# A change to a kernel

A Trainium2 kernel in raw Bass. Each change is traced through the code before it is run; then its result is given, and at the end why.

## The inputs

From the reference program:

~~~python
D_MODEL = 2048
BATCH = 1
SEQ = 128
DEPTH = 2
DEC_BATCH = 1
DEC_SEQ = 128
PAST_LEN = 128
GRID_W = 64
HEAD_DIM = 128
H_A = 6
H_B = 6
KV_B = 2
REP_B = H_B // KV_B
G_C = 4
C_GROUP = 128
W_A = H_A * HEAD_DIM
W_B = H_B * HEAD_DIM
W_C = G_C * C_GROUP
MIX_WIDTH = W_A + W_B + W_C
NA_ROWS = 8
NA_COLS = 16
WIN = 128
BLK = 128
CHUNK = 128
D_FF = -(-8 * D_MODEL // (3 * 256)) * 256
N_MOD = 6
ROPE_BASE = 10000.0
NORM_EPS = 1e-6
ATTN_SCALE = HEAD_DIM ** -0.5
Q_A = 0
K_A = Q_A + W_A
V_A = K_A + W_A
Q_B = V_A + W_A
K_B = Q_B + W_B
V_B = K_B + KV_B * HEAD_DIM
U_C = V_B + KV_B * HEAD_DIM
V_C = U_C + W_C
IN_WIDTH = V_C + W_C
kernel_name = 'hybrid_prefix_diffusion_step'
_drawn_inputs = setup_inputs
def setup_inputs(seed: int = 0) -> dict:
    key = jax.random.key(seed)
    ks = jax.random.split(key, 26)
    def nrm(k, shape, s):
        return jax.random.normal(k, shape, jnp.float32) * s
    D = D_MODEL
    return {
        'x_prompt': nrm(ks[0], (BATCH, SEQ, D), 1.0),
        'x_sample': nrm(ks[1], (DEC_BATCH, DEC_SEQ, D), 1.0),
        'cache_a_k': nrm(ks[2], (DEC_BATCH, DEPTH, H_A, PAST_LEN, HEAD_DIM), 1.0),
        'cache_a_v': nrm(ks[3], (DEC_BATCH, DEPTH, H_A, PAST_LEN, HEAD_DIM), 1.0),
        'cache_b_k': nrm(ks[4], (DEC_BATCH, DEPTH, KV_B, PAST_LEN, HEAD_DIM), 1.0),
        'cache_b_v': nrm(ks[5], (DEC_BATCH, DEPTH, KV_B, PAST_LEN, HEAD_DIM), 1.0),
        'c': nrm(ks[6], (DEC_BATCH, D), 1.0),
        'c_ctx': nrm(ks[7], (D,), 1.0),
        'mod_w': nrm(ks[8], (DEPTH, D, N_MOD * D), 0.5 * D ** -0.5),
        'mod_b': nrm(ks[9], (DEPTH, N_MOD * D), 0.02),
        'norm_mix_pre': 1.0 + nrm(ks[10], (DEPTH, D), 0.05),
        'norm_mix_post': 1.0 + nrm(ks[11], (DEPTH, D), 0.05),
        'norm_ffn_pre': 1.0 + nrm(ks[12], (DEPTH, D), 0.05),
        'norm_ffn_post': 1.0 + nrm(ks[13], (DEPTH, D), 0.05),
        'w_in': nrm(ks[14], (DEPTH, D, IN_WIDTH), D ** -0.5),
        'w_out': nrm(ks[15], (DEPTH, MIX_WIDTH, D), MIX_WIDTH ** -0.5),
        'rpb_a': nrm(ks[16], (DEPTH, H_A, 2 * NA_ROWS - 1, 2 * NA_COLS - 1), 0.3),
        'sink_b': nrm(ks[17], (DEPTH, KV_B, REP_B), 1.0),
        'gmlp_ln_g': 1.0 + nrm(ks[18], (DEPTH, W_C), 0.05),
        'gmlp_ln_b': nrm(ks[19], (DEPTH, W_C), 0.02),
        'gmlp_w': nrm(ks[20], (DEPTH, G_C, CHUNK, CHUNK), CHUNK ** -0.5),
        'gmlp_b': 1.0 + nrm(ks[21], (DEPTH, G_C, CHUNK), 0.1),
        'w_gate': nrm(ks[22], (DEPTH, D, D_FF), D ** -0.5),
        'w_up': nrm(ks[23], (DEPTH, D, D_FF), D ** -0.5),
        'w_down': nrm(ks[24], (DEPTH, D_FF, D), D_FF ** -0.5),
    }
def setup_inputs(seed=0):
    import zlib
    import numpy as np
    out = dict(_drawn_inputs(seed))
    spreads = {}
    factors = {'norm_mix_post': 2.707,
     'norm_ffn_post': 2.92,
     'rpb_a': 5.05,
     'sink_b': 8.0,
     'gmlp_ln_g': 4.256,
     'gmlp_ln_b': 8.0,
     'cache_b_k': 2.89}
    for name, (base, spread) in spreads.items():
        noise = np.random.default_rng([zlib.crc32(name.encode()), seed]).standard_normal(out[name].shape)
        drawn = base * np.exp(spread * noise) if base else spread * noise
        out[name] = __import__('jax').numpy.asarray(drawn.astype(out[name].dtype))
    for name, factor in factors.items():
        out[name] = (out[name] * factor).astype(out[name].dtype)
    return out
~~~

## The kernel

This version passes the check below. Parts that the changes do not touch are left out, as marked.

~~~python
from contextlib import ExitStack
import numpy as np
import concourse.bass as bass
from concourse import mybir
F32 = mybir.dt.float32
F32R = mybir.dt.float32r
ALU = mybir.AluOpType
ACT = mybir.ActivationFunctionType
AX_X = mybir.AxisListType.X
P = 128
D = 2048
KD = D // P
DEPTH = 2
CH = 512
ND = D // CH
NH = 6
KVB = 2
GC = 4
W_IN = 4608
W_INC = W_IN // CH
Q_A, K_A, V_A, Q_B, K_B, V_B, U_C, V_C = 0, 768, 1536, 2304, 3072, 3328, 3584, 4096
FF = 5632
FFC = FF // CH
GROUPS = [(0, 4), (4, 4), (8, 3)]
NMODC = 6 * D // CH
SCALE = float(P) ** -0.5
EPS = 1e-6
NEG = -1e30
GRID = 64
KB = 2
UNIT = KD // KB
RING = 4
LEAD = 4
IN_ONE = {1: range(0, 4), 5: range(4, 8)}
IN_FIRST, IN_SECOND = {3: range(0, 4)}, {3: range(4, 8)}
# ... lines 36 to 41 stand in the diff
LAST_TURN, GATE_TURN = 2, 4
def turn_order(l, which):
    if l == which == 0:
        return [(s, b) for b in range(ND) for s in range(2)]
# ... lines 46 to 51 left out
OUT_MODS = [{q: (h // 2, range(4 * (h % 2), 4 * (h % 2) + 4)) for h, q in enumerate((3, 6, 9, 12, 16, 18, 21, 24))},
            {2: (-1, range(4, 8))}]
OUT_FETCH = [{q + 3 + h: (mi, js[2 * h:2 * h + 2]) for q, (mi, js) in mods.items() if q > 3 for h in range(2)}
# ... lines 55 to 86 left out
def apart(m, j):
    h = 2 * m + j // 4
    for v in MOD_PE:
        if h in apart_halves(v):
            return v // 6, apart_halves(v).index(h)
    return None
# ... lines 93 to 98 stand in the diff
                - 4 * sum(a < h for w in MOD_PE for a in apart_halves(w)))
    return MOD_INIT * UNIT + MPIECES * (v - 2) + i - 4 * sum(len(apart_halves(w)) for w in MOD_PE if w < v)
def pe_pieces():
# ... lines 102 to 116 stand in the diff
    s += [("turn_ck", 0), ("turn_ck", 1), ("score", 0), ("burst", 1), ("top", 0), ("exp", 0), ("bias",), ("sinks",), ("turn", 1, 2)]
    s += [("turn_ws",), ("score", 1), ("top", 1), ("turn", 1, 4), ("turn", 1, 1), ("turn", 1, 3), ("exp", 1), ("soft", 0)]
    s += [("turn", 1, 0), ("turn_p", 0), ("burst", 2), ("soft", 1), ("mix", 0), ("norm_v", 0), ("keep", 0), ("turn_p", 1)]
# ... lines 120 to 124 left out
def att_burst(l, i):
    m, h = divmod(ATT_BURST[l] + i, 2)
    return m, range(4 * h, 4 * h + 4)
BANKS_OF = {"top": "score", "exp": "score", "keep": "mix", "lift": "gate_c", "keep_c": "turn_c"}
# ... lines 129 to 147 stand in the diff
    return [range(0, 4), range(4, 6)] if n < 2 else [range(0, 2), range(2, 4), range(4, 6)]
class Plan:
    def __init__(self):
        self.unit, self.mod, self.use = 0, 0, dict.fromkeys(BANKS, 0)
        self.fills, self.fill = dict.fromkeys(BANKS, 0), {}
        self.at = {}
# ... lines 154 to 156 left out
        self.take("X0")
        self.mods(MOD_INIT)
        for l in range(DEPTH):
            self.pre(l, 0)
# ... lines 161 to 168 stand in the diff
            self.unit += ND
            self.takes(["A0", "A1", "B0", "B1"], ND // 2)
            self.mods(MOD_OUT[l])
            self.pre(l, 1)
            for g, (_, n) in enumerate(GROUPS):
# ... lines 174 to 182 left out
        self.at[key] = (self.unit, self.mod, dict(self.use))
# ... lines 184 to 186 left out
    def takes(self, banks, n):
        for b in banks:
            self.use[b] += n
            if b in ("X0", "X1", "T"):
                self.fills[b] += n
# ... lines 192 to 230 left out
def build_program(nc, a):
    plan = Plan()
    TOTAL = plan.unit * UNIT
    xin = [a["x_prompt"][0], a["x_sample"][0]]
# ... lines 235 to 237 left out
    with ExitStack() as ctx:
        def sem(name):
            return ctx.enter_context(nc.semaphore(name))
        def sb(name, shape, dt=F32, at=ctx):
            return at.enter_context(nc.sbuf_tensor(name, shape, dt))
        bank = {b: ctx.enter_context(nc.psum_tensor(f"bank_{b}", [P, CH], F32)) for b in BANKS}
        sb("to_1024", [P, 224])
        raw = sb("raw", [P, RING, KB, CH])
        mraw = sb("mraw", [P, RING, KB, CH])
# ... lines 247 to 251 left out
        xt_hi = sb("xt_hi", [P, KD, 2 * P], F32R)
        with ExitStack() as until_mix:
            gate_ffn = sb("gate_ffn", [P, 2, D], F32, until_mix)
        xt_lo = sb("xt_lo", [P, KD, 2 * P], F32R)
# ... lines 256 to 266 left out
        hid = sb("hid", [P, 2, CH], F32, ffn)
        sil = sb("sil", [P, 2, CH], F32, ffn)
        xtmp = sb("xtmp", [P, 2, 2, 4, P], F32, ffn)
# ... lines 270 to 272 left out
        qkt = sb("qkt", [P, 20, P])
        cv = sb("cv", [P, NH + KVB, P])
        ckt = sb("ckt", [P, NH + KVB, P])
        bias = sb("bias", [P, NH, P])
# ... lines 277 to 283 left out
        vcols = sb("vcols", [P, 4 * P])
        silu_c = sb("silu_c", [P, 2, KD])
        cond = sb("cond", [P, KD * 2 + 32])
        ones_row = sb("ones_row", [P, 2, 32])
        mrow = sb("mrow", [P, CH])
        modt = sb("modt", [P, DEPTH * NMODC * 8])
        shift = sb("shift", [P, KD, 2])
        scal = sb("scal", [P, KD, 2])
# ... lines 292 to 315 left out
        PADW = 2 * GRID - 1
        rpb_pad = nc.dram_tensor("rpb_pad", [DEPTH * NH * 3, PADW], F32, kind="Internal").ap()
        rpb_rows = nc.dram_tensor("rpb_rows", [GRID, DEPTH * NH * 3, PADW], F32, kind="Internal").ap()
        gate_rows = nc.dram_tensor("gate_rows", [DEPTH * 2, 2 * KD, P], F32, kind="Internal").ap()
        filled = {b: sem(f"filled_{b}") for b in BANKS}
# ... lines 321 to 327 stand in the diff
        acc_read = sem("acc_read")
        ones_ready = sem("ones_ready")
        hi_ready = sem("hi_ready")
# ... lines 331 to 334 left out
        x_loaded = sem("x_loaded")
# ... lines 336 to 340 left out
        silu_ready = sem("silu_ready")
# ... lines 342 to 345 left out
        mrow_ready = sem("mrow_ready")
        xt_ready = sem("xt_ready")
        vec_ready = sem("vec_ready")
# ... lines 349 to 381 left out
        def place_free(engine, g):
            if g in EXTRA:
                if EXTRA[g] in ((1, 2), (1, 3)):
                    engine.wait_ge(acc_read, MOD_DVE.index(8) + 1)
            elif g >= RING:
                engine.wait_ge(w_used, last_use(g) + 1)
# ... lines 388 to 390 left out
        def mod_b(l, v):
            c = P * (1 + l) + v * KD
            return vcols[:, c:c + KD].unsqueeze(2).broadcast_to([P, KD, 2])
        def mod_t(l, v):
            c = (l * 6 + v) * KD * 2
# ... lines 396 to 421 stand in the diff
            early = (hi, 6 * 2 * P), (lo, 6 * 2 * P)
            late = (z[:, 1, :], Q_A), (z[:, 1, :], Q_B)
# ... lines 424 to 435 stand in the diff
        def sq_count(l, which):
            return 8 + 16 * edge_of(l, which)
# ... lines 438 to 451 stand in the diff
                    i = q - ring_piece(v=v)
                    if 0 <= i < MPIECES:
                        return sp.wait_ge(acc_step, dve_op(v, i, 1) + 1)
                sp.wait_ge(mod_used, PE_AT[q] + 1)
            def mod_piece(q, lv, k, n):
                src = a["mod_w"][lv, k * P:(k + 1) * P, n:n + KB * CH].rearrange("p (t n) -> p t n", n=CH)
                mod_room(q)
                sp.dma_start(mraw[:, q % RING], src).then_inc(mraw_landed[q % RING], 16)
            def apart_piece(m, j, k, col):
                l, n = apart(m, j)
                if n == 0:
                    sp.wait_ge(w_used, (plan.at[(l, "win")][0] + W_INC) * UNIT if l else QUARTER * ND)
                else:
                    sp.wait_ge(mod_used, 4 * (apart_halves(vector_of(m))[0] + 1))
                    for step, banks in plan.at[(l, "attention")]:
                        if step[0] == "turn" and step[1] == 1:
                            sp.wait_ge(filled[banks[0][0]], plan.fill[banks[0]])
                src = a["mod_w"][l, k * P:(k + 1) * P, col:col + KB * CH].rearrange("p (t n) -> p t n", n=CH)
                sp.dma_start(apart_place(n, j), src).then_inc(apart_landed[j % 4], 16)
            def piece(u, ph, src):
                if not (isinstance(u, int) and u * UNIT + ph < RING):
                    sp.wait_ge(lo_ready, u * UNIT + (ph - RING + 1))
                sp.dma_start(raw[:, ph % RING], src.rearrange("(t p) n -> p t n", p=P)).then_inc(
                    raw_landed[ph % RING], 16)
                if u * UNIT + ph in MOD_FETCH:
                    v, i = MOD_FETCH[u * UNIT + ph]
                    mod_piece(ring_piece(v=v, i=i), v // 6, i % KD, v % 6 * D + i // KD * KB * CH)
            def chunk(u, w, row0, col, pieces=UNIT, ph=0):
                for j in range(pieces):
                    piece(u, ph + j, w[row0 + j * KB * P:row0 + (j + 1) * KB * P, bass.ds(col, CH)])
            def mod_chunk(m, l, js=range(UNIT), col=None):
# ... lines 483 to 493 stand in the diff
                            apart_piece(m, j, ND * (m % ND) + j // 2, v * D + j % 2 * KB * CH)
                            continue
                        mod_piece(q, lv, ND * (m % ND) + j // 2, v * D + j % 2 * KB * CH)
            def both(u, w, col, m=0, l=0, behind={}, js=range(UNIT)):
# ... lines 498 to 503 left out
            def both_rest(u, w, col, m, l):
                for j in range(LEAD):
                    mod_chunk(m, l, LOAD_FIRST.get(j, []))
                both(u, w, col, m, l, LOAD_FIRST, range(LEAD, UNIT))
# ... lines 508 to 518 stand in the diff
                    m, js = START_FETCH[q]
                    mod_chunk(m, 0, js, start_chunk(m))
            for q in range(ND * QUARTER, ND * QUARTER + LEAD + 1):
                if q in START_FETCH:
                    m, js = START_FETCH[q]
                    mod_chunk(m, 0, js)
            for l in range(DEPTH):
                if l:
                    u, _, _ = plan.at[(l, "win")]
# ... lines 528 to 531 left out
                u, m, _ = plan.at[(l, "out")]
                w = a["w_out"][l]
                for i in range(7):
                    if i == 1 - l:
                        first_unit(u, w, 0)
                    mi, js = att_burst(l, i)
# ... lines 538 to 540 left out
                mi, js = OUT_MODS[l][min(OUT_MODS[l])]
# ... lines 542 to 566 left out
            for s in range(2):
                for n in range(ND):
                    c = slice(n * CH, (n + 1) * CH)
                    sp.wait_ge(x_new, 16 * DEPTH - 8 + ND * s + n + 1)
                    sp.dma_start(xout[s][:, c], x[:, s, c]).then_inc(x_stored, 16)
            sp.wait_ge(x_stored, 16 * 2 * ND)
        @block.gpsimd
        def _(pool):
            own = [0]
            def link(ins):
                own[0] += 1
                ins.then_inc(pool_own, 1)
                pool.wait_ge(pool_own, own[0])
            def load(dst, src, s):
                pool.dma_start(dst, src).then_inc(s, 16)
# ... lines 582 to 584 left out
            for l in range(DEPTH):
                load(vrows[0:96, 1 + l, :], a["mod_b"][l].rearrange("(t p) -> t p", p=P), const_loaded)
            load(vrows[0:16, 3, :], a["c_ctx"].rearrange("(t p) -> t p", p=P), const_loaded)
            load(vrows[16:32, 3, :], a["c"][0].rearrange("(t p) -> t p", p=P), const_loaded)
            load(vrows[32:40, 3, :], a["gmlp_b"].rearrange("l g p -> (l g) p"), const_loaded)
# ... lines 590 to 597 stand in the diff
            def gate_store(l, which):
                i = 2 * l + which
                bk, n = plan.at[(l, "gate_use", which)]
                pool.wait_ge(freed[bk], n + 2)
# ... lines 602 to 683 left out
        def _(pe):
# ... lines 685 to 688 left out
            def dense(u, pair, i, hi, lo, nk=KD, ph=0, ready=None, m=None, behind={}, first=0, last=0):
# ... lines 690 to 692 left out
                for js in (range(first), range(first, n - last), range(n - last, n)):
                    together = js.start == first and js.stop == n - last
                    for streams in [(0, 1)] if together else [(0,), (1,)]:
                        for j in js:
                            if streams[0] == 0:
                                pe.wait_ge(lo_ready, u * UNIT + (ph + j + 1))
                            for kb in range(KB):
# ... lines 700 to 702 left out
                                mm = products(pair, k, hi, lo, u * UNIT + ph + j, kb, nk, streams=streams)
# ... lines 704 to 711 left out
            def dve_vector(g):
                if g in MOD_REDUCE:
                    v = MOD_REDUCE[g]
                    pe.wait_ge(acc_step, dve_op(v, MPIECES))
                    for s in range(2):
                        for c in range(ND):
                            mm = pe.matmul(bank["M"][32 * c:32 * c + 32, :], ones_row[:, s, :],
                                           acc_of(v, c // 2, s)[:, c % 2 * CH:(c % 2 + 1) * CH], start=(s == 0), stop=(s == 1))
                    mm.then_inc(acc_read, 1)
                if g in MOD_TAIL:
                    vector_turn(vector_tail(MOD_TAIL[g]))
            def products(pair, k, hi, lo, g, kb, nk=KD, first=0, last=None, streams=(0, 1)):
                w_hi, w_lo = weights(g)
                for s in streams:
                    t = slice(s * P, (s + 1) * P)
                    for n, (xs, w) in enumerate([(lo, w_hi), (hi, w_lo), (hi, w_hi)]):
                        mm = pe.matmul(bank[f"{pair}{s}"][:], xs[:, k, t], w[:, kb, :],
                                       start=(k == first and n == 0),
# ... lines 730 to 767 stand in the diff
                        g = 32 * (k % 4)
# ... lines 769 to 774 stand in the diff
                    for i in (j, j + 1):
                        if at:
                            pe.wait_ge(apart_landed[i % 4], 16 * (2 * at[0] + at[1] + 1))
# ... lines 778 to 780 left out
                    for c in range(ND):
                        w = apart_place(at[1], j + c // 2) if at else mraw[:, ring_piece(m, j + c // 2) % RING]
                        mm = pe.matmul(bank["M"][32 * c:32 * c + 32, :], cond[:, 2 * k:2 * k + 32], w[:, c % 2, :], start=(k == 0), stop=(k == KD - 1))
                        if c % 2:
                            mm.then_inc(mod_used, 1)
            def mod_tail(m):
                if not mod_ends(m):
                    return
                if m == MOD_INIT + ND - 1:
                    pe.wait_ge(ones_ready, 1)
                vector_turn(mod_tail_of(m))
# ... lines 792 to 798 stand in the diff
                free(b, i)
                for n, t in enumerate(tiles):
                    mm = pe.transpose(bank[b][:, n * P:(n + 1) * P], t, ident[:])
                mm.then_inc(filled[b], 1)
            def turn_x(l, which, i):
                s, b = turn_order(l, which)[i]
                pe.wait_ge(xn_ready, 8 * edge_of(l, which) + i + 1)
                turn(*plan.at[(l, "pre_uses", which)][i], [f[:, s, (4 * b + t) * P:(4 * b + t + 1) * P] for t in range(4)])
            def pre(l, which):
                done = xt_count(l, which) - 9
                def ready(k, streams):
# ... lines 810 to 812 left out
                    if streams == (0,) and k in (0, 2):
                        pe.wait_ge(xt_ready, done + 1 + k // 2)
                    elif k % 4 == 0:
                        pe.wait_ge(xt_ready, done + 2 + k // 4 + 4 * streams[0])
# ... lines 817 to 980 left out
        def _(act):
            n_sq = [0]
            n_hi = [0]
            def split(u, ph):
# ... lines 985 to 989 left out
                if u * UNIT + ph in MOD_ROW:
                    v = MOD_ROW[u * UNIT + ph]
                    act.wait_ge(acc_read, MOD_DVE.index(v) + 1)
                    row(vector_tail(v))
            def fill_of(b, i):
                act.wait_ge(filled[b], plan.fill.get((b, i), i + 1) if isinstance(i, int) else i + 1)
            def square(src, dst):
# ... lines 997 to 999 left out
                act.activation(junk[:], src, ACT.Square, accum_out=dst).then_inc(sq_ready, 1)
            def high(dst, src):
                n_hi[0] += 1
                act.copy(dst, src).then_inc(hi_x, 1)
            def mod_row(i):
                if not mod_ends(i):
                    return
                act.wait_ge(mod_used, i * UNIT + UNIT)
                row(mod_tail_of(i))
# ... lines 1009 to 1015 stand in the diff
                order = turn_order(l, which)
                s, b = order[i]
                bk, n = plan.at[(l, "pre_uses", which)][i]
                fill_of(bk, n)
                if b > 1:
                    act.wait_ge(xt_ready, xt_count(l, which) - 8 + order.index((s, b - 2)) + 1)
                for t in range(4):
                    k = 4 * b + t
                    ins = act.activation(xtmp[:, b % 2, s, t, :], bank[bk][:, t * P:(t + 1) * P], ACT.Identity,
                                         scale=scal[:, k, s:s + 1], bias=shift[:, k, s:s + 1])
                ins.then_inc(freed[bk], 1)
            def pre_high(l, which, i):
                s, b = turn_order(l, which)[i]
                bk, n = plan.at[(l, "pre_uses", which)][i]
                act.wait_ge(freed[bk], n + 2)
                high(xt_hi[:, 4 * b:4 * b + 4, s * P:(s + 1) * P], xtmp[:, b % 2, s])
            def pre_pair(l, which, i):
                pre_scale(l, which, i + 1)
                pre_high(l, which, i)
                pre_high(l, which, i + 1)
# ... lines 1036 to 1038 left out
            def pre_halves(l, which):
                bk, n = plan.at[(l, "pre_uses", which)][0]
# ... lines 1041 to 1053 left out
            def turnover(l, which, u, ph, pieces, use, split):
# ... lines 1055 to 1080 left out
                act.wait_ge(vec_ready, vec_count(l2, w2))
# ... lines 1082 to 1087 left out
                pre_block(l2, w2, 3)
                split(u, ahead + 2)
                split(u, ahead + 3)
# ... lines 1091 to 1111 stand in the diff
                    kind = step[0]
                    if kind == "gelu":
                        s = step[1]
                        act.activation(z[:, s, U_C:W_IN], z[:, s, U_C:W_IN], ACT.Gelu_apprx_tanh).then_inc(gelu_ready, 1)
                    elif kind in ("turn", "turn_ck", "turn_ws"):
                        b, i = banks[0]
                        dst = {"turn": qkt, "turn_ck": ckt, "turn_ws": wst}[kind]
                        j = step[-1] if kind != "turn_ws" else 0
                        if b == "X0":
                            fill_of(b, i)
                            act.copy(dst[:, 4 * j:4 * j + 4, :], four(bank[b][:])).then_inc(freed[b], 1)
                    elif kind == "exp":
# ... lines 1124 to 1127 left out
                        for (b, i), heads in zip(banks, score_banks(n)):
                            for j, h in enumerate(heads):
                                dst = prob[:, n % 2, h, 0:w]
                                src = dst if n == 2 else bank[b][:, j * w:(j + 1) * w]
                                ins = act.activation(dst, src, ACT.Exp, bias=nmax[:, n, h:h + 1],
                                                     scale=1.0 if n == 2 else SCALE, accum_out=den[:, n, h:h + 1])
                            if n != 2:
                                ins.then_inc(freed[b], 1)
                        if ty:
                            ins = act.activation(esink[:, n, :], esink[:, n, :], ACT.Exp)
                        ins.then_inc(exp_ready, 1) if ty or n == 2 else exp_last(n)
                    elif kind == "turn_p":
                        for j, (b, i) in enumerate(banks):
                            if b == "X0":
                                fill_of(b, i)
                                k = min(4, NH * (1 + step[1] // 2) - 4 * j)
                                act.copy(pt[:, 4 * j:4 * j + k, :], four(bank[b][:])[:, 0:k, :]).then_inc(freed[b], 1)
# ... lines 1145 to 1151 left out
                    elif kind == "keep_c":
                        s = step[1]
                        b, i = banks[0]
                        fill_of(b, i)
# ... lines 1156 to 1168 stand in the diff
                if l:
                    ahead(split, u, LEAD, UNIT - LEAD)
                    for i in range(1, W_INC):
# ... lines 1172 to 1185 left out
                for g, (c0, n) in enumerate(GROUPS):
                    u, _, use = plan.at[(l, "up", g)]
# ... lines 1188 to 1231 left out
        def _(dve):
# ... lines 1233 to 1238 left out
            def split(u, ph):
# ... lines 1240 to 1244 left out
                hi, lo = weights(g)
# ... lines 1246 to 1250 left out
            def accumulate(v, i):
# ... lines 1252 to 1255 left out
                if i == 0 and MOD_DVE.index(v):
                    dve.wait_ge(acc_read, MOD_DVE.index(v))
                for s in range(2):
                    c = cond[:, 2 * k + s:2 * k + s + 1]
                    to = acc_of(v, h, s)
                    if k == 0:
                        ins = dve.tensor_scalar(to, w, c, None, ALU.mult)
                    else:
                        dve.wait_ge(acc_step, dve_op(v, i, s) - 1)
                        ins = dve.scalar_tensor_tensor(out=to, in0=w, scalar=c, in1=to, op0=ALU.mult, op1=ALU.add)
# ... lines 1266 to 1279 stand in the diff
                dst = modt[:, v * KD * 2:(v + 1) * KD * 2].rearrange("p (c t s) -> p c t s", c=ND, s=2)
                src = bank["T"][:].rearrange("p (t c q) -> p c t q", t=4, c=ND)[:, :, :, 0:2]
                dve.tensor_copy(dst, src).then_inc(freed["T"], 1)
            def mean_square(sums, n_sq, c=slice(0, 2)):
                dve.wait_ge(sq_ready, n_sq)
                link(dve.tensor_reduce(msum[:, c], sums[:, c], AX_X, ALU.add))
                dve.tensor_scalar(ms[:, c], msum[:, c], 1.0 / D, EPS, ALU.mult, ALU.add).then_inc(ms_ready, 1)
            def low(dst, src, hi, s_out):
                n_hi[0] += 1
                dve.wait_ge(hi_x, n_hi[0])
                dve.tensor_tensor(dst, src, hi.bitcast(F32), ALU.subtract).then_inc(s_out, 1)
            def norm_vectors(l, which, ks=slice(0, KD), m=None):
                v = 3 * which
                dve.wait_ge(freed["T"], (m or mod_done(l, v + 1)) + 1)
                link(dve.tensor_tensor(scal[:, ks], mod_t(l, v + 1)[:, ks], mod_b(l, v + 1)[:, ks], ALU.add))
                dve.tensor_tensor(shift[:, ks], mod_t(l, v)[:, ks], mod_b(l, v)[:, ks], ALU.add)
                dve.scalar_tensor_tensor(out=scal[:, ks], in0=scal[:, ks], scalar=1.0, in1=vec(2 * which, l)[:, ks],
                                         op0=ALU.add, op1=ALU.mult).then_inc(vec_ready, 1)
# ... lines 1298 to 1316 left out
            def pre_low(l, which, i, ks=range(4)):
                s, b = turn_order(l, which)[i]
                t = (slice(None), slice(4 * b + ks.start, 4 * b + ks.stop), slice(s * P, (s + 1) * P))
                low(xt_lo[t], xtmp[:, b % 2, s, ks.start:ks.stop], xt_hi[t], xt_ready)
            def turnover(l, which, u, ph, pieces, split):
# ... lines 1322 to 1373 left out
                dve.wait_ge(rstd_ready, rs + 4)
# ... lines 1375 to 1379 left out
                for i in range(4, 8):
                    pre_low(l2, w2, i)
            def pre_pair(l, which, i):
                pre_scale(l, which, i)
# ... lines 1384 to 1417 stand in the diff
            def read_out(u, col, pair, used=None):
                dve.wait_ge(w_used, used or u * UNIT + UNIT)
                for s in range(2):
                    dve.tensor_scalar(z[:, s, bass.ds(col, CH)], bank[f"{pair}{s}"][:], 1.0, None,
                                      ALU.mult).then_inc(freed[f"{pair}{s}"], 1)
            def gate_vector(l, which):
                v = 3 * which + 2
                dve.wait_ge(freed["T"], mod_done(l, v) + 1)
                by_k = gatev[:].rearrange("p s k -> p k s")
                link(dve.tensor_tensor(by_k, mod_t(l, v), mod_b(l, v), ALU.add))
                dve.tensor_tensor(by_k, by_k, vec(2 * which + 1, l), ALU.mult).then_inc(gate_ready, 1)
            def gates(l, which):
                if l or which:
                    dve.wait_ge(gate_stored, 16 * (2 * l + which))
                bk, i = plan.at[(l, "gate_use", which)]
                fill_of(bk, i)
                dve.tensor_copy(gate_t[:], bank[bk][0:2 * KD, 0:P]).then_inc(freed[bk], 1)
            def gated(l, which, n, s=None, n_sq=None):
# ... lines 1436 to 1438 left out
                for i in range(2) if s is None else [s]:
                    dve.wait_ge(sq_ready, n_sq or sq_count(l, which) + 2 * n + i + 1)
                    if which:
                        ins = dve.tensor_tensor(f[:, i, c], f[:, i, c], gate_ffn[:, i, c], ALU.mult)
# ... lines 1443 to 1555 left out
            dve.tensor_copy(vcols[:], bank["X0"][:]).then_inc(freed["X0"], 1)
# ... lines 1557 to 1659 left out
    col = t % GRID
# ... lines 1661 to 1683 left out
~~~

## The check

Each version is built for the chip and then run in the instruction-level simulator with its race detector on. The run must end, and the outputs must be finite and agree with the reference within bounds. A version can fail by a data race, a semaphore race, a deadlock, NaN or inf, wrong values, a read of memory that it has not written, or a refusal by the build. The simulator fills memory that was never written with NaN and refuses most reads of bytes that still belong to an earlier tile.

## Change 1, to the kernel above

~~~diff
--- before.py
+++ after.py
@@ -36,6 +36,7 @@
 LOAD_ONE = {0: [0], 1: [1], 2: [2], 3: [3], 4: [4], 5: [5], 6: [6], 7: [7]}
 LOAD_FIRST, LOAD_SECOND = ({0: [j], 2: [j + 1], 4: [j + 2], 6: [j + 3]} for j in (0, 4))
 MOD_INIT = 2 * ND
+HALVED = 2
 MOD_WIN = W_INC // 2
 MOD_OUT = [ND, 0]
 APART = 4
@@ -93,6 +94,8 @@
 def first_chunk(v):
     return MOD_INIT + ND * MOD_PE.index(v)
 def ring_piece(m=None, j=0, v=None, i=0):
+    if v is None and m < HALVED:
+        return UNIT * (j // 4) + 4 * m + j % 4
     if v is None:
         h = 2 * m + j // 4
         return (m * UNIT + j + MPIECES * sum(d < vector_of(m) for d in MOD_DVE)
@@ -102,15 +105,12 @@
     return [(m, j) for m in range(MOD_INIT + ND * len(MOD_PE)) for j in range(UNIT) if not apart(m, j)]
 def vector_of(m):
     return 0 if m < MOD_INIT else MOD_PE[(m - MOD_INIT) // ND]
-PE_AT = {ring_piece(m, j): m * UNIT + j for m, j in pe_pieces()}
-N_AT_ONCE = 3 * UNIT
-def own_place(q):
-    return RING <= q < 2 * UNIT or 2 * UNIT + RING <= q < N_AT_ONCE
+PE_AT = {ring_piece(m, j): ring_piece(m, j) if m < HALVED else m * UNIT + j for m, j in pe_pieces()}
+OWN = [*range(0, 12), *range(16, 20)]
 def ring_turn(q):
-    return q if q < RING else q - (2 * UNIT - RING) if q < 2 * UNIT + RING else q - 2 * UNIT
+    return q - (12 if q < 16 else 16)
 def ring_before(q):
-    n = ring_turn(q) - RING
-    return n if n < RING else n + (2 * UNIT - RING) if n < 2 * RING else n + 2 * UNIT
+    return q - RING if q >= 24 else q - 2 * RING
 BANKS = ["A0", "A1", "B0", "B1", "M", "X0", "X1", "T"]
 def attention_steps():
     s = [("burst", 0), ("z",), ("gelu", 0), ("turn", 0, 1), ("turn", 0, 3), ("turn", 0, 0), ("turn", 0, 2), ("turn", 0, 4), ("gelu", 1)]
@@ -129,19 +129,34 @@
 def mod_ends(m):
     return m < MOD_INIT or m % ND == ND - 1
 def mod_tail_of(m):
-    return m if m < MOD_INIT else vector_tail(vector_of(m))
+    return m + HALVED if m < MOD_INIT else vector_tail(vector_of(m))
 def vector_tail(v):
-    return MOD_INIT + v - 2
+    return MOD_INIT + v - 2 + HALVED
 QUARTER = 2 * W_INC
+PARTS = [range(0, 2), range(2, 4), range(4, 8), range(8, 12), range(12, 16)]
+VISITS = 2 * W_INC + (ND - 1) * W_INC
 def start_piece(q):
     n, r = divmod(q, QUARTER)
-    return n, r // 2, 2 * n + r % 2
-START_BURSTS = [QUARTER * n + r for n, rs in enumerate(((1, 4, 7, 10, 14), (1, 4, 7, 10, 13, 16), (1, 4, 7, 10, 13, 16), (1, 4, 7, 13)))
+    return (r // W_INC, r % W_INC, r // W_INC) if n == 0 else (n + 1, r // 2, 2 * n + r % 2)
+def start_visit(q):
+    return q if q < QUARTER else QUARTER + (q - QUARTER) // 2
+def visit_begins(q):
+    return q < QUARTER or q % 2 == 0
+def visit_ends(q):
+    return q < QUARTER or q % 2 == 1
+START_HALVES = {2: 0, 4: 1}
+START_BURSTS = [QUARTER * n + r for n, rs in enumerate(((6, 9, 11, 13), (1, 4, 7, 10, 13, 16), (1, 4, 7, 10, 13, 16), (1, 4, 7, 9, 13)))
                 for r in rs]
 START_MOD = {g: (2 + i // 2, range(4 * (i % 2), 4 * (i % 2) + 4)) for i, g in enumerate(START_BURSTS)}
-START_ENDS = {g: m for g, (m, js) in START_MOD.items() if js[0] and (m < MOD_INIT or m == MOD_INIT + ND - 1)}
-ATT_PIECE = QUARTER * 3 + 8
-START_FETCH = {g + 3 + h: (m, js[2 * h:2 * h + 2]) for g, (m, js) in START_MOD.items() if m > 2 for h in range(2)}
+START_FETCH = {g + 3 + h: (m, js[2 * h:2 * h + 2]) for g, (m, js) in START_MOD.items() for h in range(2)}
+START_ENDS = {g: mod_tail_of(m) for g, (m, js) in START_MOD.items() if js[0] and (m < MOD_INIT or m == MOD_INIT + ND - 1)}
+START_MOD.update({g: (m, range(4, 8)) for g, m in START_HALVES.items()})
+START_ENDS.update({g: HALVED + m for g, m in START_HALVES.items()})
+START_TURNS = {QUARTER * n + 12: n + 1 for n in range(ND - 1)}
+START_SCALES = {7: 1, 16: 2, QUARTER + 13: 3, 2 * QUARTER + 13: 4}
+ATT_PIECE = QUARTER * 3 + 10
+def tail_chunk(i):
+    return (start_chunk(i % HALVED), slice(2 * (i // HALVED), 2 * (i // HALVED) + 2)) if i < 2 * HALVED else (start_chunk(i - HALVED), slice(0, 4))
 def start_chunk(m):
     return (m % 2) * ND + m // 2
 def score_banks(n):
@@ -161,8 +176,8 @@
             self.mark((l, "win"))
             self.unit += W_INC
             self.mods(0 if l else MOD_WIN)
-            self.takes(["A0", "A1"], (W_INC + 1) // 2 if l else ND * W_INC // 2)
-            self.takes(["B0", "B1"], W_INC // 2 if l else ND * W_INC // 2)
+            self.takes(["A0", "A1"], ((W_INC if l else VISITS) + 1) // 2)
+            self.takes(["B0", "B1"], (W_INC if l else VISITS) // 2)
             self.mark((l, "att"))
             self.attention(l)
             self.mark((l, "out"))
@@ -321,7 +336,8 @@
         freed = {b: sem(f"freed_{b}") for b in BANKS}
         raw_landed = [sem(f"raw_landed_{i}") for i in range(RING)]
         mraw_landed = [sem(f"mraw_landed_{i}") for i in range(RING)]
-        first_landed = [sem(f"first_landed_{i}") for i in range(2 * UNIT)]
+        first_landed = [sem(f"first_landed_{i}") for i in range(len(OWN))]
+        part_scaled = [sem(f"part_scaled_{s}") for s in range(2)]
         apart_landed = [sem(f"apart_landed_{i}") for i in range(4)]
         mod_used = sem("mod_used")
         acc_step = sem("acc_step")
@@ -396,26 +412,26 @@
             return modt[:, c:c + KD * 2].rearrange("p (t c) -> p t c", c=2)
         def mod_done(l, v):
             gv = l * 6 + v
-            return (gv + 1) * ND if gv < 2 else vector_tail(gv) + 1
+            return (gv + 1) * ND + HALVED if gv < 2 else vector_tail(gv) + 1
         def acc_of(v, h, s):
             if v == 9:
                 t = (qkt[:, 0:8, :], qkt[:, 8:16, :], ckt[:], turned_b[:])[2 * h + s]
                 return t.rearrange("p h c -> p (h c)")
             return acc[:, h, s, :]
         def mod_place(q):
-            if not own_place(q):
+            if q not in OWN:
                 return mraw[:, q % RING]
-            i = q - RING
-            if i >= 2 * UNIT:
+            if q >= 16:
                 hi = spare[:].rearrange("p k t -> p (k t)")
                 lo = gate_ffn[:].rearrange("p s d -> p (s d)")
-                t = (hi, lo)[i % 2][:, (4 + 4 * (i // 2 % 2)) * 2 * P:][:, 0:KB * CH]
-                return t.rearrange("p (t n) -> p t n", t=KB)
-            if i >= 10:
-                return (hid, sil)[i - 10][:]
-            t = z[:, i // 4, i % 4 * KB * CH + 4 * P:][:, 0:KB * CH] if i < 8 else qkt[:, 8 * (i - 8):8 * (i - 7), :].rearrange(
-                "p h c -> p (h c)")
-            return t.rearrange("p (t n) -> p t n", t=KB)
+                t = (hi, lo)[q % 2][:, (4 + 4 * (q // 2 % 2)) * 2 * P:][:, 0:KB * CH]
+            elif q >= 10:
+                t = (hid, sil)[q - 10][:].rearrange("p s n -> p (s n)")
+            elif q >= 8:
+                t = qkt[:, 8 * (q - 8):8 * (q - 7), :].rearrange("p h c -> p (h c)")
+            else:
+                t = z[:, q // 4, q % 4 * KB * CH + 4 * P:][:, 0:KB * CH]
+            return t.rearrange("p (t n) -> p t n", n=CH // 2 if q < 16 else CH)
         def apart_place(n, j):
             hi = spare[:].rearrange("p k t -> p (k t)")
             lo = gate_ffn[:].rearrange("p s d -> p (s d)")
@@ -424,12 +440,12 @@
             t, c = (((hi, 12 * 2 * P), (lo, 12 * 2 * P)) + (late if n else early))[j % 4]
             return t[:, c:c + KB * CH].rearrange("p (t n) -> p t n", t=KB)
         def mraw_ready(engine, q):
-            if own_place(q):
-                engine.wait_ge(first_landed[q - RING if q < 2 * UNIT else q - 2 * RING], 16)
+            if q in OWN:
+                engine.wait_ge(first_landed[OWN.index(q)], 16)
             else:
                 engine.wait_ge(mraw_landed[q % RING], 16 * (ring_turn(q) // RING + 1))
         def xt_count(l, which):
-            return 8 + 9 * (2 * l + which)
+            return 10 + 9 * (2 * l + which)
         def z_complete(engine, l):
             for b in ("A0", "A1", "B0", "B1"):
                 engine.wait_ge(freed[b], plan.at[(l, "att")][2][b] + 1)
@@ -438,14 +454,14 @@
         def last_edge(l, which):
             return edge_of(l, which) == 2 * DEPTH - 1
         def vec_count(l, which):
-            return 2 * l + which + ND
+            return 2 * l + which + len(PARTS)
         N_CONST = 12
         N_ATT = 12
         block = ctx.enter_context(nc.Block())
         @block.sync
         def _(sp):
             def mod_room(q):
-                if q < RING or own_place(q):
+                if q < 20:
                     return
                 q = ring_before(q)
                 for v in MOD_DVE:
@@ -483,11 +499,12 @@
                 for j in js:
                     q = ring_piece(m, j)
                     if m < MOD_INIT:
-                        src = a["mod_w"][l, j * KB * P:(j + 1) * KB * P, col * CH:(col + 1) * CH]
+                        k, n, w = (j * KB * P, col * CH, CH) if m >= HALVED else (j % 4 * 4 * P, col * CH + j // 4 * (CH // 2), CH // 2)
+                        src = a["mod_w"][l, k:k + KB * CH // w * P, n:n + w]
                         mod_room(q)
-                        sp.dma_start(mod_place(q), src.rearrange("(t p) n -> p t n", p=P)).then_inc(
-                            first_landed[q - RING if q < 2 * UNIT else q - 2 * RING] if own_place(q)
-                            else mraw_landed[q % RING], 16)
+                        to = mod_place(q) if q in OWN or m >= HALVED else mraw[:, q % RING].rearrange("p t (h n) -> p (t h) n", n=w)
+                        sp.dma_start(to, src.rearrange("(t p) n -> p t n", p=P)).then_inc(
+                            first_landed[OWN.index(q)] if q in OWN else mraw_landed[q % RING], 16)
                     else:
                         lv, v = divmod(vector_of(m), 6)
                         if apart(m, j):
@@ -508,11 +525,14 @@
             def start_load(q):
                 _, c, j = start_piece(q)
                 piece(0, q, a["w_in"][0, j * KB * P:(j + 1) * KB * P, c * CH:(c + 1) * CH])
-            for m in range(2):
-                mod_chunk(m, 0, range(UNIT), start_chunk(m))
-                for q in range(1, LEAD) if m else range(1):
-                    start_load(q)
-            mod_chunk(2, 0, range(UNIT), start_chunk(2))
+            for s in range(2):
+                sp.dma_start(x[:, s, :], xin[s]).then_inc(x_loaded, 16)
+            mod_chunk(0, 0, range(0, 4), start_chunk(0))
+            start_load(0)
+            mod_chunk(1, 0, range(0, 4), start_chunk(1))
+            for q, (m, js) in enumerate(((0, range(4, 6)), (0, range(6, 8)), (1, range(4, 8)))):
+                start_load(q + 1)
+                mod_chunk(m, 0, js, start_chunk(m))
             for q in range(LEAD, ND * QUARTER):
                 start_load(q)
                 if q in START_FETCH:
@@ -590,8 +610,6 @@
             load(ident[:], a["c_ident"], const_loaded)
             load(rope[:], a["c_rope"].rearrange("p (a b) -> p a b", a=2), const_loaded)
             load(edge[:], a["c_edge"], const_loaded)
-            for s in range(2):
-                load(x[:, s, :], xin[s], x_loaded)
             def power(src, dst, s_in, n_in, s_out):
                 pool.wait_ge(s_in, n_in)
                 pool.tensor_tensor(dst, src, minus_half[:, 0:dst.shape[-1]], ALU.pow).then_inc(s_out, 1)
@@ -730,38 +748,44 @@
                                        stop=(k == (nk - 1 if last is None else last) and n == 2))
                 return mm
             def start():
-                for m in range(2):
-                    mod(m)
-                    mod_tail(m)
+                mod(0, range(0, 4))
+                start_tail(0)
                 turn_x(0, 0, 0)
                 turn_x(0, 0, 1)
+                mod(1, range(0, 4))
+                start_tail(1)
                 use = plan.at[(0, "win")][2]
                 for q in range(ND * QUARTER):
-                    n, c, j = start_piece(q)
-                    r = q % QUARTER
-                    e = W_INC * n + c
+                    p, c, j = start_piece(q)
+                    e = start_visit(q)
                     pair = "AB"[e % 2]
-                    if r % 2 == 0:
+                    if visit_begins(q):
                         for s in range(2):
                             free(f"{pair}{s}", use[f"{pair}{s}"] + e // 2)
-                    if r == 0:
-                        pe.wait_ge(xt_ready, 2 * (n + 1))
+                    pe.wait_ge(xt_ready, 2 * (p + 1))
                     pe.wait_ge(lo_ready, q + 1)
                     for kb in range(KB):
-                        mm = products(pair, j * KB + kb, xt_hi, xt_lo, q, kb, first=4 * n, last=4 * n + 3)
+                        mm = products(pair, j * KB + kb, xt_hi, xt_lo, q, kb, first=PARTS[p][0], last=PARTS[p][-1])
                     mm.then_inc(w_used, 1)
                     if q in START_MOD:
                         mod(*START_MOD[q])
                     if q - 2 in START_ENDS:
-                        mod_tail(START_ENDS[q - 2])
-                    if n + 1 < ND and r == 12:
-                        turn_x(0, 0, 2 * n + 2)
-                        turn_x(0, 0, 2 * n + 3)
+                        start_tail(START_ENDS[q - 2])
+                    if q in START_TURNS:
+                        turn_x(0, 0, 2 * START_TURNS[q])
+                        turn_x(0, 0, 2 * START_TURNS[q] + 1)
+            def start_tail(i):
+                if i == vector_tail(2):
+                    pe.wait_ge(ones_ready, 1)
+                vector_turn(i)
             def mod(m, js=range(UNIT)):
                 if m >= MOD_INIT:
                     return mod_quarter(m, js)
                 for j in js:
                     mraw_ready(pe, ring_piece(m, j))
+                    if m < HALVED:
+                        halved_piece(m, j)
+                        continue
                     w = mod_place(ring_piece(m, j))
                     for kb in range(KB):
                         k = j * KB + kb
@@ -769,6 +793,14 @@
                         mm = pe.matmul(bank["M"][g:g + 32, :], cond[:, 2 * k:2 * k + 32], w[:, kb, :],
                                        start=(k < 4), stop=(k >= KD - 4))
                     mm.then_inc(mod_used, 1)
+            def halved_piece(m, j):
+                q = ring_piece(m, j)
+                w = mod_place(q) if q in OWN else mraw[:, q % RING].rearrange("p t (h n) -> p (t h) n", n=CH // 2)
+                for t in range(4):
+                    k = 4 * (j % 4) + t
+                    mm = pe.matmul(bank["M"][32 * t:32 * t + 32, 0:CH // 2], cond[:, 2 * k:2 * k + 32], w[:, t, :],
+                                   start=(k < 4), stop=(k >= KD - 4))
+                mm.then_inc(mod_used, 1)
             def mod_quarter(m, js):
                 for j in js[::2]:
                     at = apart(m, j)
@@ -792,7 +824,7 @@
             def vector_turn(i):
                 pe.wait_ge(mrow_ready, i + 1)
                 free("T", i)
-                for t in range(4):
+                for t in range(2 if i < 2 * HALVED else 4):
                     mm = pe.transpose(bank["T"][:, t * P:(t + 1) * P], mrow[:, t * P:(t + 1) * P], ident[:])
                 mm.then_inc(filled["T"], 1)
             def turn(b, i, tiles):
@@ -1009,7 +1041,27 @@
             def row(i):
                 if i:
                     act.wait_ge(filled["T"], i)
-                act.copy(mrow[:], bank["M"][:]).then_inc(mrow_ready, 1)
+                c = slice(0, CH // 2 if i < 2 * HALVED else CH)
+                act.copy(mrow[:, c], bank["M"][:, c]).then_inc(mrow_ready, 1)
+            def start_row(i):
+                act.wait_ge(mod_used, 4 * (i + 1) if i < 2 * HALVED else
+                            (i - HALVED) * UNIT + UNIT if i - HALVED < MOD_INIT else (MOD_INIT + ND) * UNIT)
+                row(i)
+            def pre_part(p):
+                fill_of(*plan.at[(0, "pre_uses", 0)][1])
+                bk, n = plan.at[(0, "pre_uses", 0)][1]
+                for k in PARTS[p]:
+                    ins = act.activation(xtmp[:, 0, 1, k, :], bank[bk][:, k * P:(k + 1) * P], ACT.Identity,
+                                         scale=scal[:, k, 1:2], bias=shift[:, k, 1:2])
+                ins.then_inc(freed[bk] if p else part_scaled[1], 1)
+                for s in range(2):
+                    bk, n = plan.at[(0, "pre_uses", 0)][s]
+                    if p:
+                        act.wait_ge(freed[bk], n + 2)
+                    else:
+                        act.wait_ge(part_scaled[s], 1)
+                    ks = slice(PARTS[p][0], PARTS[p][-1] + 1)
+                    high(xt_hi[:, ks, s * P:(s + 1) * P], xtmp[:, 0, s, ks])
             def pre_scale(l, which, i):
                 if not scaled_by_act(l, which, i):
                     return
@@ -1091,21 +1143,24 @@
                 for i in range(4, 8):
                     pre_block(l2, w2, i)
             def start():
-                mod_row(0)
+                start_row(0)
                 split(0, 0)
-                mod_row(1)
+                start_row(1)
                 act.wait_ge(vec_ready, 1)
-                pre_pair(0, 0, 0)
+                pre_part(0)
                 for q in range(1, LEAD):
                     split(0, q)
                 for q in range(ND * QUARTER):
-                    n, r = divmod(q, QUARTER)
                     split(0, q + LEAD)
                     if q - 1 in START_ENDS:
-                        mod_row(START_ENDS[q - 1])
-                    if n + 1 < ND and r == 13:
-                        act.wait_ge(vec_ready, n + 2)
-                        pre_pair(0, 0, 2 * n + 2)
+                        start_row(START_ENDS[q - 1])
+                    if q in START_SCALES:
+                        p = START_SCALES[q]
+                        act.wait_ge(vec_ready, p + 1)
+                        if p == 1:
+                            pre_part(p)
+                        else:
+                            pre_pair(0, 0, 2 * (p - 1))
             def attention(l):
                 z_complete(act, l)
                 for step, banks in plan.at[(l, "attention")]:
@@ -1156,13 +1211,13 @@
                         high(xt_hi[:, 12:16, s * P:(s + 1) * P], four(bank[b][:]))
             def exp_last(n):
                 act.activation(esink[:, n, 0:1], nmax[:, n, 0:1], ACT.Copy).then_inc(exp_ready, 1)
-            act.wait_ge(freed["X0"], 2)
-            act.activation(silu_c[:].rearrange("p c t -> p (c t)"), vcols[:, 3 * P:3 * P + 2 * KD],
-                           ACT.Silu).then_inc(silu_ready, 1)
             act.wait_ge(x_loaded, 32)
             for n in range(ND):
                 for s in range(2):
                     square(x[:, s, n * CH:(n + 1) * CH], ssx[:, s, n:n + 1])
+            act.wait_ge(freed["X0"], 2)
+            act.activation(silu_c[:].rearrange("p c t -> p (c t)"), vcols[:, 3 * P:3 * P + 2 * KD],
+                           ACT.Silu).then_inc(silu_ready, 1)
             start()
             for l in range(DEPTH):
                 u, _, _ = plan.at[(l, "win")]
@@ -1266,14 +1321,18 @@
                     ins.then_inc(acc_step, 1)
             def fill_of(b, i):
                 dve.wait_ge(filled[b], plan.fill.get((b, i), i + 1) if isinstance(i, int) else i + 1)
-            def mod_cols(i, col=None):
+            def mod_cols(i):
                 if not mod_ends(i):
                     return
-                if i >= MOD_INIT:
-                    return vector_cols(vector_of(i))
-                dve.wait_ge(filled["T"], mod_tail_of(i) + 1)
-                dst = modt[:, col * 8:col * 8 + 8].rearrange("p (t s) -> p t s", s=2)
-                src = bank["T"][:].rearrange("p (t g q) -> p t q g", t=4, g=4)[:, :, 0:2, :]
+                vector_cols(vector_of(i))
+            def start_cols(i):
+                if i == vector_tail(2):
+                    return vector_cols(2)
+                dve.wait_ge(filled["T"], i + 1)
+                col, ts = tail_chunk(i)
+                n = ts.stop - ts.start
+                dst = modt[:, col * 8:col * 8 + 8].rearrange("p (t s) -> p t s", s=2)[:, ts]
+                src = bank["T"][:, 0:n * P].rearrange("p (t g q) -> p t q g", t=n, g=4)[:, :, 0:2, :]
                 dve.tensor_reduce(dst, src, AX_X, ALU.add).then_inc(freed["T"], 1)
             def vector_cols(v):
                 dve.wait_ge(filled["T"], vector_tail(v) + 1)
@@ -1384,34 +1443,42 @@
                 pre_low(l, which, i)
                 pre_low(l, which, i + 1)
             def start():
-                def part(n):
-                    norm_vectors(0, 0, slice(4 * n, 4 * n + 4), 2 * (n + 1))
-                    dve.wait_ge(vec_ready, n + 1)
-                    pre_pair(0, 0, 2 * n)
-                mod_cols(0, start_chunk(0))
+                def part(p):
+                    ks = slice(PARTS[p][0], PARTS[p][-1] + 1)
+                    norm_vectors(0, 0, ks, 2 * (p + 1))
+                    dve.wait_ge(vec_ready, p + 1)
+                    if p > 1:
+                        return pre_pair(0, 0, 2 * (p - 1))
+                    bk, n = plan.at[(0, "pre_uses", 0)][0]
+                    fill_of(bk, n)
+                    for k in PARTS[p]:
+                        ins = dve.tensor_scalar(xtmp[:, 0, 0, k, :], bank[bk][:, k * P:(k + 1) * P], scal[:, k, 0:1],
+                                                shift[:, k, 0:1], ALU.mult, ALU.add)
+                    ins.then_inc(freed[bk] if p else part_scaled[0], 1)
+                    for i in range(2):
+                        pre_low(0, 0, i, PARTS[p])
+                start_cols(0)
                 split(0, 0)
-                mod_cols(1, start_chunk(1))
+                start_cols(1)
                 part(0)
                 for q in range(1, LEAD):
                     split(0, q)
                 normal(0, 0, 4, 5, 6, 7)
                 for q in range(ND * QUARTER):
-                    n, c, _ = start_piece(q)
-                    r = q % QUARTER
+                    p, c, _ = start_piece(q)
                     split(0, q + LEAD)
-                    if r % 2:
-                        read_part(n, c, q)
+                    if visit_ends(q):
+                        read_part(p, c, q)
                     if q - 3 in START_ENDS:
-                        m = START_ENDS[q - 3]
-                        mod_cols(m, start_chunk(m))
-                    if n + 1 < ND and r == 13:
-                        part(n + 1)
-            def read_part(n, c, q):
+                        start_cols(START_ENDS[q - 3])
+                    if q in START_SCALES:
+                        part(START_SCALES[q])
+            def read_part(p, c, q):
                 dve.wait_ge(w_used, q + 1)
                 for s in range(2):
-                    b = f"{'AB'[(W_INC * n + c) % 2]}{s}"
+                    b = f"{'AB'[start_visit(q) % 2]}{s}"
                     t = z[:, s, c * CH:(c + 1) * CH]
-                    if n:
+                    if p:
                         dve.tensor_tensor(t, t, bank[b][:], ALU.add).then_inc(freed[b], 1)
                     else:
                         dve.tensor_scalar(t, bank[b][:], 1.0, None, ALU.mult).then_inc(freed[b], 1)
~~~

### Trace

1. The hunks in order.
   - Constants: `HALVED = 2`.
   - `ring_piece`, `PE_AT`, `OWN`, `ring_turn` and `ring_before` renumber the first mod pieces.
   - `mod_tail_of` and `vector_tail` shift by 2.
   - The start schedule changes: `PARTS`, `VISITS`, `start_piece`, `START_BURSTS`, `START_HALVES`, `START_ENDS`, `START_TURNS`, `START_SCALES`, `ATT_PIECE`, `tail_chunk`.
   - Plan: uses of A0..B1 follow `VISITS`.
   - Semaphores: `first_landed` has 16 entries, and `part_scaled` is new.
   - `mod_done`, `mod_place`, `mraw_ready`, `xt_count` and `vec_count` are recounted.
   - SP: `mod_room` threshold 20, halved sources, x loaded by SP, new start order. Pool loses the x load.
   - PE: `start`, `start_tail`, `halved_piece` (bank M), `vector_turn` (bank T).
   - ACT: `row`, `start_row`, `pre_part`, `start`, with the squares moved before Silu.
   - DVE: `start_cols`, `part`, `read_part`.

2. Ring numbering.
   - m=0 gives q 0..3 and 8..11. m=1 gives 4..7 and 12..15. m=2 gives 16..23.
   - PE consumes mod(0,0-3), mod(1,0-3), mod(0,4-7) at start q=2 and mod(1,4-7) at q=4. `mod_used` therefore reads 4, 8, 12, 16, which agrees with `PE_AT` for q<16.
   - Piece 20 takes mraw slot 0 after piece 12: `ring_before(20)` = 12, wait 13. Piece 24 follows 20, wait 21. Both are right.
   - Landing counts: `ring_turn` of 12..15 is 0..3, wait 16; 20..23 gives 4..7, wait 32; 24 gives 8, wait 48. These match the DMAs on each slot. This closes.

3. Own places. Are they overwritten early?
   - Pieces 0..7 lie in z from column 512. DVE first writes z columns 512.. at q=1 after `w_used` 2, and PE has read them before that in program order.
   - Pieces 8, 9 sit in qkt and 10, 11 in hid and sil, each 1024 floats.
   - Pieces 16..19 lie at offsets 1024 and 2048, k 4..11. Those k are scaled first at `START_SCALES` 16, behind `vec_ready` 3, which needs T tails of m=2 and m=3. Closed.

4. Could SP and PE block each other?
   - `START_FETCH` for g=6 is 9, 10; g=9 is 12, 13; g=11 is 14, 15; g=13 is 16, 17.
   - `start_load(10)` needs `lo_ready` 7, which is behind PE's q=6.
   - `start_load(13)` needs `lo_ready` 10, which PE's q=9 products also need.
   - The fetch at 14 needs `mod_used` 21, given by burst 9, whose pieces were issued at 12 and 13. No cycle shows.

5. Visits and counts.
   - `start_piece(0)` = (0,0,0), (8) = (0,8,0), (9) = (1,0,1), (18) = (2,0,2), (71) = (4,8,7). With KB=2 the k are 0,1; 2,3; 4,5; and finally 14,15, matching PARTS.
   - `start_visit(71)` = 18+26 = 44, and `VISITS` = 18+27 = 45.
   - `xt_ready`: two per part, ten in all, which equals `xt_count(0,0)`. `vec_ready`: five. part(1) waits for freed T 5, part(2) for 7, part(4) for 11, matching tails 0..3, 0..5 and 0..9.
   - xtmp reuse at b=2, s=0 waits for 10-8+0+1 = 3, the low of part 1 on s=0. Right.

6. x loads: SP issues both with 16 each, and ACT waits 32 before the squares. `halved_piece` writes rows 32t..32t+31, columns 0..255 of M. `row` copies those 256 columns and two transposes read them. The columns are legal and written.

7. Bank M reuse: what keeps PE from starting the next burst before ACT has copied the last one out?
   - `mod` waits only in `mraw_ready(pe, ...)`, a DMA count. `halved_piece` waits for nothing.
   - The only PE wait on ACT's copy is `pe.wait_ge(mrow_ready, i + 1)` in `vector_turn`.
   - In `start`, each q runs `if q in START_MOD: mod(*START_MOD[q])` and only then `if q - 2 in START_ENDS: start_tail(...)`.
   - A chunk ending at g is protected from g+3 on, never at g+2.
   - The old bursts 1, 4, 7, 10, 14 kept at least 3 between a chunk's end and the next burst, so the tail at g+2 always came first.

8. First trips with the new numbers.
   - q=2: mod(0,4-7) raises `mod_used` to 12. q=3: products only.
   - q=4: START_MOD[4] = (1, 4-7) writes M[.., 0:256] with start set for k<4. Then `q - 2 = 2` runs `start_tail(2)`, which waits for `mrow_ready` 3.
   - ACT copies M for tail 2 at its loop q=3: `start_row(START_ENDS[2])`, wait `mod_used` 12, then `act.copy(mrow[:, c], bank["M"][:, c])`.
   - The write at PE q=4 and this read touch the same bank and bytes.

9. Does some other wait order them indirectly?
   - PE at q=4 needs `lo_ready` 5, made in loop 0.
   - It needs A free for e=4, which comes from DVE `read_part` of q=2. That follows DVE split(0,6), which needs ACT's split of 6, in ACT loop 2.
   - ACT's `start_row(2)` is in loop 3, after split(0,7). None of these reaches it.
   - `xt_ready` 2 is older. Pieces 12..15 are issued right after `start_load(3)`, with no wait on ACT.
   - The path is open. PE can overwrite M before or during the copy.

10. The same gap elsewhere.
    - Burst q=6, mod(2,0-3), against tail 3 copied in ACT loop 5. A is free at e=6 after DVE q=4, tied to ACT loop 4 only.
    - Burst q=11, mod(3,0-3), against tail 4 copied in ACT loop 10. Its pieces 24..27 wait for `mod_used` 21..24, not `mrow_ready`.
    - A middle trip, 37 and 40 for m=7: the tail is at 42 and the next burst at 43, protected.
    - The last, 63: tail at 65, burst at 67, protected.

11. The PSUM page of the Trainium skill says that a TensorE write and a ScalarE read in one bank and quadrant at once raise a collision, and that the chip does not arbitrate. Here all four quadrants of M are written and read.

12. Weighing. Ring slots, counts, visits and part scaling hold on the printed lines. The new bursts at q=4, 6 and 11 precede the only wait on the copy of bank M, so unordered accesses exist on every run, even where timing would give right numbers. Wrong values would follow only if PE wins. The forecast is a race on bank M between PE and ACT, first at start q=4.

Verdict before the run: it fails with a data race (chance of passing: 8 in 100).

### Result

The version failed with a data race.

~~~text
PsumBankConflict: PSUM bank conflict (core 0): Activation READ(bank_M) and the earlier PE WRITE(bank_M) both use PSUM bank 4, partitions 0-31, and nothing orders them: the earlier instruction is PE instruction #125 and engine Activation is only synchronized with PE instructions through #112.
Prior Instruction I-2655 :  PE Matmult wait:S[mraw_landed_0]>=16 out=[dt.float32@bank_M_set:[[512, 32], [1, 256]]] in=[dt.float32@mraw_set:[[4096, 128], [1, 256]], dt.float32@cond_set:[[64, 128], [1, 32]]] start_tensor_calc=True stop_tensor_calc=False tile_size=(128, 32) tile_position=(0, 0) 
Current Instruction I-14483 : ACT TensorCopy wait:S[filled_T]>=2 out=[dt.float32@mrow_set:[[512, 128], [1, 256]]] in=[dt.float32@bank_M_set:[[512, 128], [1, 256]]]  update:S[mrow_ready]++1
~~~

## Trying a fix

Steps 7 and 8 found this fault. PE #125, waiting mraw_landed_0 >= 16, is piece 12, first of the q=4 burst; Activation's copy with filled_T >= 2 is tail 2. Taking `start_tail` before `mod` supplies the missing mrow_ready wait, at q=6 and q=11 (step 10) too.

~~~diff
--- before.py
+++ after.py
@@ -768,8 +768,8 @@
                         mm = products(pair, j * KB + kb, xt_hi, xt_lo, q, kb, first=PARTS[p][0], last=PARTS[p][-1])
                     mm.then_inc(w_used, 1)
+                    if q - 2 in START_ENDS:
+                        start_tail(START_ENDS[q - 2])
                     if q in START_MOD:
                         mod(*START_MOD[q])
-                    if q - 2 in START_ENDS:
-                        start_tail(START_ENDS[q - 2])
                     if q in START_TURNS:
                         turn_x(0, 0, 2 * START_TURNS[q])
~~~

At q=4, 6 and 11 PE now waits for `mrow_ready` 3, 4 and 5 before it writes bank M. Those copies need `mod_used` 12, 16 and 24, which earlier bursts supply, and splits that need only products already done, so no deadlock should arise. No count changes. The remaining risk is a second fault that the early race hid, perhaps in the plan's left-out lines for bank T or in the part scaling. Chance of passing: 77 in 100.

The patched version passed the check.

The patch cures the fault: the check passed (the patched version was not run on a chip), and PE now waits for ACT's copy before each burst it could overtake. The swap changes the order at q=4, 6 and 11, where a tail and a burst fall together. The overlap of those bursts with the copies that it takes away is the fault itself. The failed run does not show the q=6 and q=11 faults separately. A `mrow_ready` wait before each new chunk would also do.

## Why change 1 failed

Two engines' accesses to one PSUM bank and quadrant need an order between them, reads included. The rule is in the message and in the PSUM page of the Trainium skill. Before the change `mod_tail` followed each opening chunk at once, and the later bursts' spacing did the rest. A chip is exposed too (not run): a matmul can overwrite the sum before the copy, or collide with it, where that page reports wrong reads and an error.

The trace in hindsight. The forecast was right. Steps 7 to 9 decided it and name the reported pair. Step 10's pairs, q=6 and q=11, are real by the same rule; no run shows them by themselves, and the patched version orders both.

Step 12 is false in "Wrong values would follow only if PE wins". A colliding read mostly returns wrong data, so an overlap with ACT's read already under way is enough, as step 9's "before or during the copy" allows.

Step 4 has one order reversed in "which is behind PE's q=6": PE's products at q=6 wait for `lo_ready` 7 themselves, through `pe.wait_ge(lo_ready, q + 1)`, so that count comes before them. Its finding that no cycle shows stands. Step 3 rests on left-out lines for what `spare` shares with `xt_hi`; the patched version keeps those places and passed, which supports it in the simulator only.

To carry over. When bursts into a reused PSUM bank are rescheduled, compare the smallest gap from a chunk's end to the next burst with the delay of the wait on the copy out, and look at which of the two is issued first where they fall in the same trip.
